# A change to a kernel

A Trainium2 kernel in Tile for eight cores. Each change is traced through the code before it is run; then its result is given, and at the end why.

## The inputs

From the reference program:

~~~python
D_MODEL = 2048
BATCH = 1
SEQ = 256
DEPTH = 2
CHUNK = 64
N_MIXERS = 4
HEAD_DIM = 128
MIX_HEADS = D_MODEL // HEAD_DIM
DIFF_QK_DIM = HEAD_DIM // 2
Q_BLOCK = 128
N_BUCKETS = 32
BUCKET_MAX_DIST = 128
GMLP_WIDTH = D_MODEL
GMLP_BLOCK = 128
GMLP_GROUPS = MIX_HEADS
SWA_WINDOW = 128
SWA_WINDOW_CHUNKS = SWA_WINDOW // CHUNK
SWA_KV_HEADS = MIX_HEADS // 4
SSM_WIDTH = D_MODEL // 2
SSM_GROUP = 16
SSM_GROUPS = SSM_WIDTH // SSM_GROUP
SSM_STATE = 64
MEM_LEN = 256
MEM_HEADS = 4
MEM_WIDTH = MEM_HEADS * HEAD_DIM
FFN_HIDDEN = ((8 * D_MODEL // 3 + 255) // 256) * 256
A_PROJ = 2 * MIX_HEADS * 2 * DIFF_QK_DIM + MIX_HEADS * HEAD_DIM
A_OUT = MIX_HEADS * HEAD_DIM
B_PROJ = 2 * GMLP_WIDTH
B_OUT = GMLP_WIDTH
C_PROJ = (MIX_HEADS + 2 * SWA_KV_HEADS) * HEAD_DIM
C_OUT = MIX_HEADS * HEAD_DIM
D_PROJ = SSM_WIDTH
D_OUT = SSM_WIDTH
EPS = 1e-6
kernel_name = 'hybrid_chunk_causal_trunk'
~~~

The reference program's inputs, by name, type and shape, before any split over the cores:

~~~text
x: bfloat16 [1, 256, 2048]
mem: bfloat16 [1, 256, 2048]
rel_bias: bfloat16 [32, 16]
norm_mix_g: bfloat16 [2, 2048]
norm_mem_g: bfloat16 [2, 2048]
norm_ffn_g: bfloat16 [2, 2048]
mem_w_kv: bfloat16 [2, 2048, 1024]
mem_q_norm_g: bfloat16 [2, 128]
mem_k_norm_g: bfloat16 [2, 128]
ffn_w_gate: bfloat16 [2, 2048, 5632]
ffn_w_up: bfloat16 [2, 2048, 5632]
ffn_w_down: bfloat16 [2, 5632, 2048]
a_w_in: bfloat16 [1, 2048, 6656]
a_w_out: bfloat16 [1, 2560, 2048]
a_q_norm_g: bfloat16 [1, 64]
a_k_norm_g: bfloat16 [1, 64]
a_lambda_q1: bfloat16 [1, 64]
a_lambda_k1: bfloat16 [1, 64]
a_lambda_q2: bfloat16 [1, 64]
a_lambda_k2: bfloat16 [1, 64]
a_subln_g: bfloat16 [1, 128]
b_w_in: bfloat16 [1, 2048, 4608]
b_w_out: bfloat16 [1, 2560, 2048]
b_ln_g: bfloat16 [1, 2048]
b_ln_b: bfloat16 [1, 2048]
b_w_s: bfloat16 [1, 16, 128, 128]
b_b_s: bfloat16 [1, 16, 128]
c_w_in: bfloat16 [0, 2048, 3584]
c_w_out: bfloat16 [0, 2560, 2048]
c_q_norm_g: bfloat16 [0, 128]
c_k_norm_g: bfloat16 [0, 128]
c_sinks: bfloat16 [0, 16]
d_w_in: bfloat16 [0, 2048, 1536]
d_w_out: bfloat16 [0, 1536, 2048]
d_lambda_re: bfloat16 [0, 64, 64]
d_lambda_im: bfloat16 [0, 64, 64]
d_log_dt: bfloat16 [0, 64]
d_B_re: bfloat16 [0, 64, 64, 16]
d_B_im: bfloat16 [0, 64, 64, 16]
d_C_re: bfloat16 [0, 64, 16, 64]
d_C_im: bfloat16 [0, 64, 16, 64]
d_D: bfloat16 [0, 64, 16]
d_glu_w: bfloat16 [0, 1024, 2048]
d_glu_b: bfloat16 [0, 2048]
~~~

## The kernel

This version passes the check below.

~~~python
import numpy as np
import ml_dtypes
from contextlib import ExitStack
from concourse import mybir
import concourse.bass as bass
BF = mybir.dt.bfloat16
F32 = mybir.dt.float32
AF = mybir.ActivationFunctionType
ALU = mybir.AluOpType
AX = mybir.AxisListType
A8 = ("core_a", "core_b", "hbm")
EPS = 1e-6
T = 128
D = 2048
HID = 704
PAYO = 320
PAYX = 272
UNIT = 3072
RING = 11
NB4 = 13
def input_shard_spec():
    return {
        "mem_w_kv": (None, None, A8),
        "norm_ffn_g": (None, A8),
        "ffn_w_gate": (None, None, A8),
        "ffn_w_up": (None, None, A8),
        "ffn_w_down": (None, A8, None),
        "a_w_out": (None, None, A8),
        "b_w_out": (None, None, A8),
        "b_w_s": (None, A8, None, None),
        "b_b_s": (None, A8, None),
        "b_ln_g": (None, A8),
        "b_ln_b": (None, A8),
        "rel_bias": (None, A8),
    }
def _buckets():
    edges = [8, 12, 16, 23, 32, 46, 64, 91]
    res = []
    for rel in range(-255, 129):
        n = abs(rel)
        b = n if n < 8 else 7 + sum(n >= e for e in edges)
        res.append(b + (16 if rel > 0 else 0))
    return res
def kernel(tc, ins, outs):
    with ExitStack() as es:
        _body(tc, tc.nc, ins, outs, es)
def _body(tc, nc, ins, outs, es):
    G = [list(range(8))]
    pid = nc.partition_id()
    bf = ml_dtypes.bfloat16
    PE, ACT, DVE, POOL, SP = nc.tensor, nc.scalar, nc.vector, nc.gpsimd, nc.sync
    cst = np.zeros((128, 256), dtype=np.float32)
    cst[:, 0:128] = np.eye(128)
    cst[:, 128:256] = np.eye(128)[::-1]
    c_bf = nc.inline_tensor(cst.astype(bf), name="cmat")
    oh = np.zeros((32, 384), dtype=np.float32)
    for i, b in enumerate(_buckets()):
        oh[b, i] = 1.0
    c_oh = nc.inline_tensor(oh.astype(bf), name="onehot")
    cp = es.enter_context(tc.sbuf_pool(name="const", bufs=1))
    wp = es.enter_context(tc.sbuf_pool(name="w", bufs=1))
    ap = es.enter_context(tc.sbuf_pool(name="act", bufs=1))
    xp = es.enter_context(tc.sbuf_pool(name="xch", bufs=1))
    big = es.enter_context(tc.sbuf_pool(name="big", bufs=NB4))
    resp = es.enter_context(tc.sbuf_pool(name="res", bufs=6))
    pm = es.enter_context(tc.psum_pool(name="pm", bufs=6))
    pt = es.enter_context(tc.psum_pool(name="pt", bufs=2))
    dp = es.enter_context(tc.tile_pool(name="dram", bufs=1, space=bass.MemoryType.DRAM))
    def mmt(name="mm"):
        return pm.tile([128, 512], F32, name=name, tag="mm")
    def tpt(name="tp"):
        return pt.tile([128, 512], F32, name=name, tag="tp")
    def tptb(name="tpb"):
        return pt.tile([128, 1024], BF, name=name, tag="tp")
    def b4(name, shape=(128, D), dt=BF):
        return big.tile(list(shape), dt, name=name, tag="b4")
    def rtile(name, shape=(128, 2, 128)):
        return resp.tile(list(shape), F32, name=name, tag="res")
    def at(shape, dt, name, **kw):
        return ap.tile(list(shape), dt, name=name, **kw)
    def ct(shape, dt, name):
        return cp.tile(list(shape), dt, name=name)
    o_all = [xp.tile([128, 8, PAYO], BF, name=f"oall{h}") for h in range(2)]
    x_all = [xp.tile([128, 8, PAYX], BF, name=f"xall{h}") for h in range(2)]
    rec = [[xp.tile([128, 8, 128], BF, name=f"rec{h}{j}") for j in range(2)] for h in range(2)]
    st_all = [xp.tile([128, 8, 2], F32, name=f"st{h}") for h in range(2)]
    f_all = [t[:].rearrange("p r f -> p (r f)")[:, 0:2048].rearrange("p (r f) -> p r f", r=8) for t in o_all]
    shared = [t[:] for t in o_all + x_all + st_all + rec[0] + rec[1]]
    cc = es.enter_context(tc.collective(replica_groups=G, shared_outs=shared, sems=28))
    sems = list(cc.sems)
    es.enter_context(tc.manual_schedule())
    def allgather(dst, src):
        s = sems.pop(0)
        inc = cc.remote_dma_broadcast_einops(dst, src, remote_sem=s, repeat="R p f -> S p R f")
        cc.wait_inc(s, inc, acquire=[dst])
    def alltoall(dst, src):
        s = sems.pop(0)
        inc = cc.remote_dma_broadcast_einops(dst[:], src, remote_sem=s, rearrange="R p S f -> S p R f")
        cc.wait_inc(s, inc, acquire=[dst[:]])
    hist = []
    sync_dep = mybir.DependencyInfo(mybir.DependencyClass.Sync, mybir.DependencyReason.DATA)
    flight = {"n": 3}
    def wdma(out, in_, limit=True, gate=None):
        i = SP.dma_start(out=out, in_=in_).ins
        n = flight["n"]
        if limit and len(hist) >= n:
            tc.add_manual_dep(i, hist[-n].name, sync_dep, reason="bound the weight queue")
        if gate is not None:
            tc.add_manual_dep(i, gate.name, sync_dep, reason="let the exchange go first")
        hist.append(i)
    def unit(name):
        return wp.tile([128, UNIT], BF, name=name, tag="ring", bufs=RING)
    def load_in(src, nblk, plan, name, limit):
        v = src[:, 0:nblk * 2048].rearrange("(k p) (s c) -> p k s c", p=128, s=nblk)
        tiles, used, where = {}, {}, {}
        for u, s, a, b in plan:
            if u not in tiles:
                tiles[u], used[u] = unit(name), 0
            t, o = tiles[u], used[u]
            wdma(t[:, o * 256:(o + b - a) * 256].rearrange("p (k c) -> p k c", c=256),
                 v[:, a:b, s, bass.ds(pid * 256, 256)], limit)
            for k in range(a, b):
                where[k, s] = (t, (o + k - a) * 256)
            used[u] += b - a
            yield u, s
        def get(k, s):
            t, o = where[k, s]
            return t[:, o:o + 256]
        yield get
    def load_x(src, nblk, t, limit):
        wdma(t[:], src[:, nblk * 2048:].rearrange("(k p) c -> p k c", p=128)[:, :, bass.ds((pid // 2) * 128, 128)], limit)
    def load_out(src, name, limit=True):
        r = []
        v = src.rearrange("(k p) c -> p k c", p=128)
        for q in range(2):
            t = unit(name)
            tv = t[:, 0:2560].rearrange("p (k c) -> p k c", c=256)
            wdma(tv, v[:, q * 10:q * 10 + 10, :], limit)
            r += [tv[:, k, :] for k in range(10)]
        return r
    def load_gu(l, grp, res):
        h0, h1 = ((0, 384), (384, 704))[grp]
        w = h1 - h0
        g = ins["ffn_w_gate"][l].rearrange("(k p) c -> p k c", p=128)
        u = ins["ffn_w_up"][l].rearrange("(k p) c -> p k c", p=128)
        in_b4 = l == 1 and grp == 1
        k = 0
        while k < 16:
            n = min(3 if in_b4 else 4, 16 - k)
            t = b4(f"gub{l}") if in_b4 else unit(f"gu{l}")
            tv = t[:, 0:n * 2 * w].rearrange("p (k c) -> p k c", c=2 * w)
            wdma(tv[:, :, 0:w], g[:, k:k + n, h0:h1])
            wdma(tv[:, :, w:2 * w], u[:, k:k + n, h0:h1])
            res += [tv[:, q, :] for q in range(n)]
            k += n
            yield
    def load_down(l, gate=None):
        r = []
        s = ins["ffn_w_down"][l]
        for q in range(6):
            t = b4(f"wd{l}_{q}")
            if q == 5:
                POOL.memset(t[64:128, :], 0.0)
                wdma(t[0:64, :], s[640:704, :])
            else:
                wdma(t[:], s[q * 128:(q + 1) * 128, :], True, gate if q == 0 else None)
            r.append(t)
        return r
    xt, mt, wkv = [None, None], [None, None], [None, None]
    hT, hL, memT = [None] * 2, [None] * 2, [None] * 2
    wg, wl = [None] * 2, [None] * 2
    kshape = (128, 16, 128)
    xt[0] = b4("xt0")
    SP.dma_start(out=xt[0][:], in_=ins["x"][0, 0:128, :])
    cmat = ct([128, 256], BF, "cmat_sb")
    ACT.dma_start(out=cmat[:], in_=c_bf[:, :])
    rowsA = ct([64, 128], BF, "rowsA")
    ACT.dma_start(out=rowsA[0:32, :], in_=ins["norm_mix_g"].rearrange("l (o p) -> (l o) p", p=128))
    ACT.dma_start(out=rowsA[32:64, :], in_=ins["norm_mem_g"].rearrange("l (o p) -> (l o) p", p=128))
    ident = cmat[:, 0:128]
    jflip = cmat[:, 128:256]
    R_MEM, R_F, R_Q, R_K, R_SUB, R_MQ, R_MK, R_BS = 32, 0, 4, 5, 6, 7, 9, 11
    rowsB = ct([32, 128], BF, "rowsB")
    DVE.memset(rowsB[:], 0.0)
    lv = ct([1, 4, 64], BF, "lv")
    rb = ct([32, 2], BF, "rb")
    ohs = at([32, 384], BF, "ohs", tag="m1", bufs=5)
    small = []
    def sm(out, in_):
        small.append((out, in_))
    for r, k in ((R_Q, "a_q_norm_g"), (R_K, "a_k_norm_g")):
        sm(rowsB[r:r + 1, :].rearrange("p (a b) -> p a b", a=2), ins[k][0:1, :].unsqueeze(1).to_broadcast([1, 2, 64]))
    sm(rowsB[R_SUB:R_SUB + 1, :], ins["a_subln_g"][0:1, :])
    sm(rowsB[R_MQ:R_MQ + 2, :], ins["mem_q_norm_g"][:, :])
    sm(rowsB[R_MK:R_MK + 2, :], ins["mem_k_norm_g"][:, :])
    sm(rowsB[R_BS:R_BS + 2, :], ins["b_b_s"][0, :, :])
    sm(rowsB[R_F:R_F + 4, :], ins["norm_ffn_g"].rearrange("l (o p) -> (l o) p", p=128))
    sm(rb[:], ins["rel_bias"][:, :])
    sm(ohs[:], c_oh[:, :])
    for i, k in enumerate(("a_lambda_q1", "a_lambda_q2", "a_lambda_k1", "a_lambda_k2")):
        sm(lv[:, i, :], ins[k][0:1, :])
    def smalls(n):
        for _ in range(n):
            if small:
                o, i = small.pop(0)
                POOL.dma_start(out=o, in_=i)
    w0 = []
    for h in range(2):
        mt[h] = b4(f"mt{h}")
    wkv[0] = b4("wkv0", kshape)
    hT[0], hL[0] = b4("hT0", kshape), b4("hL0", kshape)
    memT[0], memT[1] = b4("memT0", kshape), b4("memT1", kshape)
    wg[0], wl[0] = b4("wg0", kshape), b4("wl0", kshape)
    wx0 = b4("wx0", kshape)
    xt[1] = b4("xt1")
    hT[1], hL[1] = b4("hT1", kshape), b4("hL1", kshape)
    wkv[1] = b4("wkv1", kshape)
    wg[1], wl[1] = b4("wg1", kshape), b4("wl1", kshape)
    def load_kv(l):
        wdma(wkv[l][:], ins["mem_w_kv"][l].rearrange("(k p) c -> p k c", p=128), False)
    smalls(14)
    plan0 = [(0, 0, 0, 4), (0, 1, 0, 4), (0, 2, 0, 4), (1, 0, 4, 8), (1, 1, 4, 8), (1, 2, 4, 8),
             (2, 0, 8, 16), (3, 1, 8, 16), (2, 2, 8, 12), (3, 2, 12, 16)]
    for r in load_in(ins["a_w_in"][0], 3, plan0, "win0", False):
        if r == (0, 2):
            SP.dma_start(out=xt[1][:], in_=ins["x"][0, 128:256, :])
        if r == (1, 2):
            SP.dma_start(out=mt[0][:], in_=ins["mem"][0, 0:128, :])
            SP.dma_start(out=mt[1][:], in_=ins["mem"][0, 128:256, :])
            load_kv(0)
        w0 = r
    load_x(ins["a_w_in"][0], 3, wx0, False)
    load_kv(1)
    epst = ct([128, 1], F32, "epst")
    DVE.memset(epst[:], EPS)
    mhalf = ct([128, 2], F32, "mhalf")
    DVE.memset(mhalf[:], -0.5)
    ones_b = ct([128, 128], BF, "ones_b")
    DVE.memset(ones_b[:], 1.0)
    ones_f = ct([128, 128], F32, "ones_f")
    DVE.memset(ones_f[:], 1.0)
    identf = ct([128, 128], F32, "identf")
    actb = [at([128, 6, 128], BF, f"actb{i}") for i in range(2)]
    for t in actb:
        POOL.memset(t[64:128, 5, :], 0.0)
    gvA = ct([128, 64], F32, "gvA")
    gm1 = ct([128, 2], F32, "gm1")
    gv = ct([128, 32], F32, "gv")
    gder = ct([128, 5], F32, "gder")
    def prep_a():
        DVE.tensor_copy(identf[:], ident)
        gp = tptb("gpa")
        PE.transpose(gp[:, 0:64], rowsA[:], ident[0:64, 0:64])
        DVE.tensor_copy(gvA[:], gp[:, 0:64])
    nlam = ct([128, 1], F32, "nlam")
    bias = [ct([128, 256], BF, f"bias{h}") for h in range(2)]
    bdr = dp.tile([2, 384], BF, name="bdr")
    bvec = at([2, 384], BF, "bvec", tag="m1", bufs=5)
    def prep_b():
        gp = tptb("gpb")
        PE.transpose(gp[:, 0:32], rowsB[:], ident[0:32, 0:32])
        bp = tpt("bp")
        PE.matmul(bp[0:2, 0:384], lhsT=rb[:], rhs=ohs[:], start=True, stop=True)
        DVE.tensor_copy(gv[:], gp[:, 0:32])
        ACT.activation(bvec[:], bp[0:2, 0:384], AF.Copy)
        DVE.tensor_copy(gm1[:], gvA[:, bass.ds(pid * 2 + 16, 2)])
        DVE.memset(gder[:], 0.0)
        DVE.tensor_scalar(gder[0:64, 0:1], gv[0:64, R_Q:R_Q + 1], 0.125, None, ALU.mult)
        DVE.tensor_scalar(gder[64:128, 1:2], gv[64:128, R_Q:R_Q + 1], 0.125, None, ALU.mult)
        DVE.tensor_scalar(gder[:, 2:3], gv[:, R_SUB:R_SUB + 1], 0.8, None, ALU.mult)
        DVE.tensor_scalar(gder[:, 3:5], gv[:, R_MQ:R_MQ + 2], 128.0 ** -0.5, None, ALU.mult)
    def prep_l():
        lprod = at([1, 2, 64], F32, "lprod", tag="m1", bufs=5)
        DVE.tensor_tensor(lprod[:], lv[:, 0:2, :], lv[:, 2:4, :], ALU.mult)
        lsum = at([1, 2], F32, "lsum")
        DVE.tensor_reduce(lsum[:], lprod[:], AX.X, ALU.add)
        lexp = at([1, 2], F32, "lexp")
        ACT.activation(lexp[:], lsum[:], AF.Exp)
        nlam1 = at([1, 1], F32, "nlam1")
        DVE.scalar_tensor_tensor(nlam1[:], lexp[:, 1:2], -0.2, lexp[:, 0:1], ALU.add, ALU.subtract)
        return nlam1
    def prep_c(nlam1):
        nlp = tpt("nlp")
        PE.matmul(nlp[:, 0:1], lhsT=ones_f[0:1, :], rhs=nlam1[:], start=True, stop=True)
        DVE.tensor_copy(nlam[:], nlp[:, 0:1])
    def bias_dma():
        SP.dma_start(out=bdr[:], in_=bvec[:])
        for h in range(2):
            src = bdr[h:h + 1, 0:256]
            SP.dma_start(out=bias[h][:], in_=bass.AP(src.tensor, src.offset, [[1, 128], [1, 256]]))
    def bias_mask():
        for h in range(2):
            POOL.memset(bias[h][64:128, 192:256], -1e30)
    def rstd_act(dst, src, scale):
        ACT.activation(dst, src, AF.Ln, scale=scale, bias=epst[:, 0:1])
        ACT.activation(dst, dst, AF.Exp, scale=-0.5)
    kvt, qzt = b4("kvt", (128, 4, 256), F32), b4("qzt", (128, 2, 2, 2, 128), F32)
    kT = [kvt[:, h, :].rearrange("p (a t) -> p a t", a=2) for h in range(2)]
    vv = [kvt[:, 2 + h, :] for h in range(2)]
    qz = [qzt[:, h] for h in range(2)]
    qx = [ct([128, 128], F32, f"qx{h}") for h in range(2)]
    toff = (pid % 2) * 64
    def tok_rstd(src, junk):
        ss = at([128, 1], F32, "ss", bufs=2)
        ACT.activation(junk, src, AF.Square, accum_out=ss[:])
        rs = at([128, 1], F32, "rs0", bufs=4)
        rstd_act(rs[:], ss[:], 1.0 / D)
        return rs
    rsx, rsm = [None, None], [None, None]
    def x_trans(h):
        rsx[h] = tok_rstd(xt[h][:], hL[h][:].rearrange("p k t -> p (k t)"))
        tps = []
        for g in range(2):
            ps = tptb("xtp")
            for k in range(8):
                PE.transpose(ps[:, k * 128:(k + 1) * 128], xt[h][:, (g * 8 + k) * 128:(g * 8 + k + 1) * 128], ident)
            tps.append(ps)
        pieces = []
        for q in range(4):
            g, o = q // 2, (q % 2) * 512
            xg = at([128, 4, 128], F32, "xgt", tag="t2", bufs=4)
            sl_ = slice(q * 4, q * 4 + 4)
            DVE.tensor_tensor(xg[:], tps[g][:, o:o + 512].rearrange("p (k t) -> p k t", t=128),
                              gvA[:, sl_].unsqueeze(2).to_broadcast([128, 4, 128]), ALU.mult)
            ACT.activation(hT[h][:, sl_, :], xg[:], AF.Copy)
            pieces.append((xg, sl_))
        for xg, sl_ in pieces:
            (DVE, POOL)[h].tensor_tensor(hL[h][:, sl_, :], xg[:], hT[h][:, sl_, :], ALU.subtract)
    ps_q, ps_v = [None, None], []
    def in_mm(h, ks):
        if ps_q[h] is None:
            ps_q[h] = mmt("qk")
            ps_v.append(mmt("vx"))
        pv = ps_v[h][:, 0:256]
        for src, lo in ((hT, 0), (hL, 1)):
            for k in ks:
                f, e = k == 0 and lo == 0, k == 15 and lo == 1
                PE.matmul(ps_q[h][:, 0:256], lhsT=src[h][:, k, :], rhs=w0(k, 0), start=f, stop=False)
                PE.matmul(ps_q[h][:, 256:512], lhsT=src[h][:, k, :], rhs=w0(k, 1), start=False, stop=e)
                if lo == 0:
                    PE.matmul(pv, lhsT=src[h][:, k, :], rhs=w0(k, 2), start=f, stop=k == 15)
    def in_mmx(h):
        for src in (hT, hL):
            for k in range(16):
                PE.matmul(ps_v[h][:, 256:384], lhsT=src[h][:, k, :], rhs=wx0[:, k, :],
                          start=src is hT and k == 0, stop=src is hL and k == 15)
    def in_norm(h):
        rs = rsx[h]
        ps1 = ps_q[h]
        sq = at([128, 512], F32, "sqq", tag="ft", bufs=3)
        ss = at([128, 8], F32, "ss9", bufs=2)
        ACT.activation(sq[:], ps1[:], AF.Square, scale=rs[:, 0:1])
        DVE.tensor_reduce(ss[:], sq[:].rearrange("p (g d) -> p g d", d=64), AX.X, ALU.add)
        r8 = at([128, 8], F32, "r9", bufs=2)
        rstd_act(r8[:], ss[:], 1.0 / 64)
        DVE.tensor_scalar(r8[:], r8[:], rs[:, 0:1], None, ALU.mult)
        qn = at([128, 512], F32, "qn", tag="ft", bufs=3)
        DVE.tensor_tensor(qn[:].rearrange("p (g d) -> p g d", d=64),
                          ps1[:].rearrange("p (g d) -> p g d", d=64),
                          r8[:].unsqueeze(2).to_broadcast([128, 8, 64]), ALU.mult)
        ACT.activation(vv[h], ps_v[h][:, 0:256], AF.Copy, scale=rs[:, 0:1])
        return qn
    def in_qt(h, qn):
        tp = tpt("qkt")
        for b in range(4):
            PE.transpose(tp[:, b * 128:(b + 1) * 128], qn[:, b * 128:(b + 1) * 128], identf[:])
        ACT.activation(kvt[:, h, :], tp[:, 256:512], AF.Copy, scale=gv[:, R_K:R_K + 1])
        for i in range(2):
            DVE.tensor_scalar(qz[h][:, :, i, :], tp[:, 0:256].rearrange("p (a t) -> p a t", t=128),
                              gder[:, i:i + 1], None, ALU.mult)
    def inx_norm(h):
        px = ps_v[h][:, 256:384]
        qn = at([128, 128], F32, "qnx", tag="m1", bufs=5)
        ss = at([128, 1], F32, "ssx", bufs=2)
        ACT.activation(qn[:], px, AF.Square, scale=rsx[h][:, 0:1], accum_out=ss[:])
        rstd_act(ss[:], ss[:], 1.0 / 128)
        DVE.tensor_scalar(qn[:], px, rsx[h][:, 0:1], ss[:, 0:1], ALU.mult, ALU.mult)
        return qn
    def qx_t(l, h, qn):
        tx = tpt("qxt")
        PE.transpose(tx[:, 0:128], qn[:], identf[:])
        DVE.tensor_scalar(qx[h][:], tx[:, 0:128], gder[:, 3 + l:4 + l], None, ALU.mult)
    def mem_sq(h):
        rsm[h] = tok_rstd(mt[h][:], (wg, wl)[h][0][:].rearrange("p k t -> p (k t)"))
    def mem_trans(h):
        for g in range(2):
            ps = tptb("mtp")
            for k in range(8):
                PE.transpose(ps[:, k * 128:(k + 1) * 128], mt[h][:, (g * 8 + k) * 128:(g * 8 + k + 1) * 128], ident)
            dst = memT[h][:, g * 8:(g + 1) * 8, :].rearrange("p k t -> p (k t)")
            DVE.tensor_copy(dst, ps[:])
    def mem_w(l, engs, qs=range(4), cpool=False):
        c = R_MEM + 16 * l
        for q in qs:
            sl_ = slice(q * 4, q * 4 + 4)
            wf = at([128, 4, 128], F32, "wf", tag="wf", bufs=2)
            eng = engs[q % 2]
            eng.tensor_tensor(wf[:], wkv[l][:, sl_, :], gvA[:, c + q * 4:c + q * 4 + 4].unsqueeze(2).to_broadcast([128, 4, 128]), ALU.mult)
            if cpool:
                POOL.tensor_copy(wg[l][:, sl_, :], wf[:])
            else:
                ACT.activation(wg[l][:, sl_, :], wf[:], AF.Copy)
            eng.tensor_tensor(wl[l][:, sl_, :], wf[:], wg[l][:, sl_, :], ALU.subtract)
    kv_dst = {0: [[x_all[0][:, :, 0:128], x_all[1][:, :, 0:128]], [x_all[0][:, :, 128:256], x_all[1][:, :, 128:256]]],
              1: [[rec[h][j][:] for j in range(2)] for h in range(2)]}
    ps_kv = [None, None]
    def mem_mm(l):
        ps_kv[l] = mmt("kvp")
        for w in (wg[l], wl[l]):
            for k in range(16):
                for h in range(2):
                    PE.matmul(ps_kv[l][:, h * 128:(h + 1) * 128], lhsT=memT[h][:, k, :], rhs=w[:, k, :],
                              start=w is wg[l] and k == 0 and h == 0, stop=w is wl[l] and k == 15 and h == 1)
    def mem_send(l):
        pf = at([128, 256], F32, "kvf", tag="m1", bufs=5)
        ph = at([128, 256], BF, "kvh")
        pl = at([128, 256], BF, "kvl")
        for h in range(2):
            DVE.tensor_scalar(pf[:, h * 128:(h + 1) * 128], ps_kv[l][:, h * 128:(h + 1) * 128], rsm[h][:, 0:1], None, ALU.mult)
        ACT.activation(ph[:], pf[:], AF.Copy)
        DVE.tensor_tensor(pl[:], pf[:], ph[:], ALU.subtract)
        if l == 0:
            allgather(x_all[0][:, :, 0:256], ph[:])
            allgather(x_all[1][:, :, 0:256], pl[:])
        else:
            for h in range(2):
                allgather(rec[h][0][:], ph[:, h * 128:(h + 1) * 128])
                allgather(rec[h][1][:], pl[:, h * 128:(h + 1) * 128])
    kmT = [ct([128, 256], F32, f"kmT{l}") for l in range(2)]
    vm = [ct([128, 256], F32, f"vm{l}") for l in range(2)]
    def mem_post(l):
        ksl = at([128, 2, 128], F32, "ksl", tag="m1", bufs=5)
        sq = at([128, 256], F32, "sqm", tag="ft", bufs=3)
        ss = at([128, 2], F32, "ssm")
        vml = vm[l][:].rearrange("p (h d) -> p h d", h=2)
        sel = lambda h, j, off: kv_dst[l][h][j][:, bass.ds((pid // 2) + off, 1), :].rearrange("p o d -> p (o d)")
        for h in range(2):
            DVE.tensor_tensor(ksl[:, h, :], sel(h, 0, 0), sel(h, 1, 0), ALU.add)
        DVE.tensor_tensor(sq[:], ksl[:].rearrange("p h d -> p (h d)"), ksl[:].rearrange("p h d -> p (h d)"), ALU.mult)
        DVE.tensor_reduce(ss[:], sq[:].rearrange("p (h d) -> p h d", h=2), AX.X, ALU.add)
        rstd_act(ss[:], ss[:], 1.0 / 128)
        for h in range(2):
            DVE.tensor_tensor(vml[:, h, :], sel(h, 0, 4), sel(h, 1, 4), ALU.add)
        kn = at([128, 2, 128], F32, "kn", tag="m1", bufs=5)
        DVE.tensor_tensor(kn[:], ksl[:], ss[:].unsqueeze(2).to_broadcast([128, 2, 128]), ALU.mult)
        return kn
    def mem_kt(l, kn):
        tp = tpt("kmt")
        for h in range(2):
            PE.transpose(tp[:, h * 128:(h + 1) * 128], kn[:, h, :], identf[:])
        DVE.tensor_scalar(kmT[l][:], tp[:, 0:256], gv[:, R_MK + l:R_MK + l + 1], None, ALU.mult)
    def cross_s(l, h):
        s = mmt("cs")
        PE.matmul(s[:, 0:256], lhsT=qx[h][:], rhs=kmT[l][:], start=True, stop=True)
        nm = at([128, 1], F32, "cnm", bufs=2)
        DVE.tensor_reduce(nm[:], s[:, 0:256], AX.X, ALU.max, negate=True)
        e = at([128, 256], F32, "ce", tag="m1", bufs=5)
        sm_ = at([128, 1], F32, "csm", bufs=2)
        ACT.activation(e[:], s[:, 0:256], AF.Exp, bias=nm[:, 0:1], accum_out=sm_[:])
        DVE.reciprocal(sm_[:], sm_[:])
        DVE.tensor_scalar(e[:], e[:], sm_[:, 0:1], None, ALU.mult)
        return e
    def cross_t(e):
        tp = tpt("cpt")
        for b in range(2):
            PE.transpose(tp[:, b * 128:(b + 1) * 128], e[:, b * 128:(b + 1) * 128], identf[:])
        pT = at([128, 256], F32, "cpT", tag="m1", bufs=5)
        ACT.activation(pT[:], tp[:, 0:256], AF.Copy)
        return pT
    def cross_o(l, pT, pay):
        o = mmt("co")
        for b in range(2):
            PE.matmul(o[:, 0:128], lhsT=vm[l][:, b * 128:(b + 1) * 128], rhs=pT[:, b * 128:(b + 1) * 128], start=(b == 0), stop=(b == 1))
        DVE.tensor_copy(pay[:, 256:320], o[:, bass.ds(toff, 64)])
    def attn_s(h, hd):
        nk = h + 1
        W = nk * 128
        s = mmt("as")
        sv = s[:, 0:2 * W].rearrange("p (i k) -> p i k", i=2)
        PE.matmul(sv, lhsT=jflip, rhs=bias[hd][:, 256 - W:256].unsqueeze(1).to_broadcast([128, 2, W]), start=True, stop=False)
        for i in range(2):
            for b in range(nk):
                PE.matmul(sv[:, i, b * 128:(b + 1) * 128], lhsT=qz[h][:, hd, i, :], rhs=kT[b][:, hd, :],
                          start=False, stop=(i == 1 and b == nk - 1))
        nm = at([128, 2], F32, "anm", bufs=2)
        sm_ = at([128, 2], F32, "asm", bufs=2)
        e = at([128, 2, 256], F32, "ae", tag="t2", bufs=4)
        DVE.tensor_reduce(nm[:], sv, AX.X, ALU.max, negate=True)
        for i in range(2):
            ACT.activation(e[:, i, 0:W], sv[:, i, :], AF.Exp, bias=nm[:, i:i + 1], accum_out=sm_[:, i:i + 1])
        return e, sm_
    def attn_c(h, hd, e, sm_):
        W = (h + 1) * 128
        DVE.reciprocal(sm_[:], sm_[:])
        DVE.tensor_scalar(e[:, 1, 0:W], e[:, 1, 0:W], sm_[:, 1:2], nlam[:, 0:1], ALU.mult, ALU.mult)
        DVE.scalar_tensor_tensor(e[:, 0, 0:W], e[:, 0, 0:W], sm_[:, 0:1], e[:, 1, 0:W], ALU.mult, ALU.add)
    def attn_t(h, hd, e, aT):
        W = (h + 1) * 128
        tp = tpt("atp")
        for b in range(h + 1):
            PE.transpose(tp[:, b * 128:(b + 1) * 128], e[:, 0, b * 128:(b + 1) * 128], identf[:])
        ACT.activation(aT[:, hd, 0:h + 1, :], tp[:, 0:W].rearrange("p (b t) -> p b t", t=128), AF.Copy)
    def attn_o(h, aT):
        o = mmt("ao")
        for hd in range(2):
            for b in range(h + 1):
                PE.matmul(o[:, hd * 128:(hd + 1) * 128], lhsT=vv[b][:, hd * 128:(hd + 1) * 128], rhs=aT[:, hd, b, :],
                          start=(b == 0), stop=(b == h))
        sq = at([128, 256], BF, "aosq")
        ACT.activation(sq[:], o[:, 0:256], AF.Square)
        return o, sq
    def attn_n(h, o, sq, pay):
        PE.matmul(o[:, 256:512], lhsT=ones_b[:], rhs=sq[:], start=True, stop=True)
        r = at([128, 256], F32, "aor", tag="ft", bufs=3)
        rstd_act(r[:], o[:, 256:512], 1.0 / 128)
        DVE.scalar_tensor_tensor(pay[:, 0:256], o[:, 0:256], gder[:, 2:3], r[:], ALU.mult, ALU.mult)
    xres = []
    def own_x():
        for h in range(2):
            ps = tptb("xop")
            for j in range(2):
                PE.transpose(ps[:, j * 128:(j + 1) * 128], xo[:, h, j * 128:(j + 1) * 128], ident)
            t = rtile(f"xres{h}")
            ACT.activation(t[:].rearrange("p j t -> p (j t)"), ps[:, 0:256], AF.Copy)
            xres.append(t)
    x1, x2 = [None, None], [None, None]
    def send_x(xn, g, dst):
        pay = at([128, PAYX], BF, "xpay", bufs=2)
        sq = at([128, 2, 128], BF, "xsq", bufs=2)
        ACT.activation(sq[:], xn[:], AF.Square)
        DVE.tensor_tensor(pay[:, 0:256].rearrange("p (j t) -> p j t", j=2), xn[:],
                          g.unsqueeze(2).to_broadcast([128, 2, 128]), ALU.mult)
        DVE.memset(pay[:, 258:PAYX], 0.0)
        def fin():
            ps = tpt("xst")
            for j in range(2):
                PE.matmul(ps[:, 0:1], lhsT=sq[:, j, :], rhs=ones_b[:, 0:1], start=(j == 0), stop=(j == 1))
            DVE.tensor_copy(pay[:, 256:257], ps[:, 0:1])
            i = DVE.tensor_tensor(pay[:, 257:258], ps[:, 0:1], pay[:, 256:257], ALU.subtract)
            allgather(dst[:], pay[:])
            return i.ins
        return fin
    def recv_rstd(src):
        ss = at([128, 1], F32, "rss", bufs=2)
        DVE.tensor_reduce(ss[:], src[:, :, 256:258], AX.XY, ALU.add)
        rs = at([128, 1], F32, "rrs", bufs=4)
        POOL.tensor_scalar(ss[:], ss[:], 1.0 / D, EPS, ALU.mult, ALU.add)
        POOL.tensor_tensor(rs[:], ss[:], mhalf[:, 0:1], ALU.pow)
        return rs
    def outproj(h, w, res):
        oa = o_all[h]
        x1[h] = rtile("x1")
        ps = mmt("op")
        for j in range(2):
            for k in range(20):
                rhs = oa[:, k // 2, (k % 2) * 128:(k % 2) * 128 + 128] if k < 16 else oa[:, 2 * (k - 16):2 * (k - 16) + 2, 256:320]
                PE.matmul(ps[:, j * 128:j * 128 + 128], lhsT=w[k][:, j * 128:(j + 1) * 128], rhs=rhs, start=(k == 0), stop=(k == 19))
            DVE.tensor_tensor(x1[h][:, j, :], ps[:, j * 128:j * 128 + 128], res[:, j, :], ALU.add)
    rsbt = [None, None]
    def up_rs(h):
        rs = recv_rstd(x_all[h])
        dg = at([128, 128], F32, "dg")
        DVE.tensor_scalar(dg[:], identf[:], rs[:, 0:1], None, ALU.mult)
        return dg
    def up_rb(h, dg):
        rp = tpt("rsbp")
        PE.matmul(rp[:, 0:128], lhsT=ones_f[:], rhs=dg[:], start=True, stop=True)
        rsbt[h] = at([128, 128], F32, "rsb", bufs=2)
        ACT.activation(rsbt[h][:], rp[:, 0:128], AF.Copy)
    def ffn(l, h, wgu, wdn):
        xa = x_all[h]
        act = actb[h]
        dg = up_rs(h)
        rhs = lambda k: xa[:, k // 2, (k % 2) * 128:(k % 2) * 128 + 128]
        rsb4 = lambda n, p0=0, p1=128: rsbt[h][p0:p1, :].unsqueeze(1).to_broadcast([p1 - p0, n, 128])
        pv = lambda ps, n: ps[:, 0:n * 128].rearrange("p (n t) -> p n t", t=128)
        def tiles(w, ps, cols):
            n = len(cols)
            for i in range(16 * n):
                k, q = i // n, i % n
                PE.matmul(ps[:, q * 128:(q + 1) * 128], lhsT=w[k][:, cols[q]:cols[q] + 128], rhs=rhs(k),
                          start=(i == 0), stop=(i == 16 * n - 1))
                if i % 16 == 15:
                    yield
        for grp in range(2):
            pg, pu = mmt("pg"), mmt("pu")
            n = (3, 2)[grp]
            w = wgu[grp]
            yield from tiles(w, pg, [0, 128, 256])
            if grp == 0:
                up_rb(h, dg)
            yield from tiles(w, pu, [384 + q * 128 for q in range(n)])
            sl = at([128, 3, 128], F32, "sl", tag="m1", bufs=5)
            us = at([128, 3, 128], F32, "us", tag="m1", bufs=5)
            gs = at([128, 3, 128], F32, "gs", tag="ft", bufs=3)
            DVE.tensor_tensor(gs[:], pv(pg, 3), rsb4(3), ALU.mult)
            ACT.activation(sl[:], gs[:], AF.Silu)
            if grp == 0:
                DVE.tensor_tensor(us[:], pv(pu, 3), rsb4(3), ALU.mult)
                DVE.tensor_tensor(act[:, 0:3, :], sl[:], us[:], ALU.mult)
            else:
                DVE.tensor_copy(us[0:64, 0, :], gs[64:128, 2, :])
                DVE.tensor_tensor(us[64:128, 0:2, :], pv(pu, 2)[0:64], rsb4(2, 0, 64), ALU.mult)
                DVE.tensor_tensor(us[0:64, 1:3, :], pv(pu, 2)[64:128], rsb4(2, 64, 128), ALU.mult)
                DVE.tensor_tensor(act[:, 3:5, :], sl[:, 0:2, :], us[:, 0:2, :], ALU.mult)
                DVE.tensor_tensor(act[0:64, 5, :], sl[0:64, 2, :], us[0:64, 2, :], ALU.mult)
            yield
        for j in range(2):
            pay = at([128, 8, 128], BF, "dpay", tag="t2", bufs=4)
            for half in range(2):
                ps = mmt("dn")
                if l == 0:
                    for q in range(4):
                        c0 = (half * 4 + q) * 256 + j * 128
                        for k in range(6):
                            PE.matmul(ps[:, q * 128:(q + 1) * 128], lhsT=wdn[k][:, c0:c0 + 128], rhs=act[:, k, :], start=(k == 0), stop=(k == 5))
                else:
                    for k in range(6):
                        wv = wdn[k][:].rearrange("p (s c) -> p s c", s=8)[:, half * 4:half * 4 + 4, j * 128:(j + 1) * 128]
                        PE.matmul(ps[:].rearrange("p (s c) -> p s c", s=4), lhsT=act[:, k, :], rhs=wv, start=(k == 0), stop=(k == 5))
                dst = pay[:, half * 4:half * 4 + 4, :].rearrange("p s t -> p (s t)")
                if half == 0:
                    ACT.activation(dst, ps[:], AF.Copy)
                else:
                    DVE.tensor_copy(dst, ps[:])
                if half == 0:
                    yield
            alltoall(rec[h][j], pay[:])
            yield
    def sum_rec(h, j, res, dst):
        s_ = at([128, 128], F32, "rsum", bufs=2)
        DVE.tensor_reduce(s_[:], rec[h][j][:].rearrange("p r t -> p t r"), AX.X, ALU.add)
        DVE.tensor_tensor(dst, s_[:], res, ALU.add)
    wsT = ct([128, 2, 128], BF, "wsT")
    wsl = ct([128, 2, 128], BF, "wsl")
    lng = ct([128, 256], BF, "lng")
    lnb = ct([128, 256], BF, "lnb")
    def gmlp_load():
        SP.dma_start(out=wsl[:], in_=ins["b_w_s"][0].rearrange("g i j -> i g j"))
        SP.dma_start(out=lng[:], in_=ins["b_ln_g"][0:1, :].to_broadcast([128, 256]))
        SP.dma_start(out=lnb[:], in_=ins["b_ln_b"][0:1, :].to_broadcast([128, 256]))
    def gmlp_prep():
        tp = tptb("wst")
        for g in range(2):
            PE.transpose(tp[:, g * 128:(g + 1) * 128], wsl[:, g, :], ident)
        DVE.tensor_copy(wsT[:].rearrange("p g t -> p (g t)"), tp[:, 0:256])
        DVE.memset(wsT[64:128, :, 0:64], 0.0)
    uu = [ct([128, 256], BF, f"uu{h}") for h in range(2)]
    vg = [ct([128, 256], F32, f"vg{h}") for h in range(2)]
    ps_u = [None, None]
    def in1_mm(h, w, wx, part):
        xa = x_all[h]
        lh = lambda k: xa[:, k // 2, (k % 2) * 128:(k % 2) * 128 + 128]
        if part == 0:
            ps_u[h] = (mmt("vx1"), mmt("uu"))
            ps1, ps2 = ps_u[h]
            for k in range(16):
                PE.matmul(ps1[:, 0:256], lhsT=lh(k), rhs=w(k, 1), start=(k == 0), stop=(k == 15))
        elif part == 1:
            ps1, ps2 = ps_u[h]
            for k in range(16):
                PE.matmul(ps1[:, 256:384], lhsT=lh(k), rhs=wx[:, k, :], start=(k == 0), stop=(k == 15))
        else:
            ps1, ps2 = ps_u[h]
            for k in range(16):
                PE.matmul(ps2[:, 0:256], lhsT=lh(k), rhs=w(k, 0), start=(k == 0), stop=(k == 15))
    def in1_v(h, rs):
        ACT.activation(vg[h][:], ps_u[h][0][:, 0:256], AF.Gelu, scale=rs[:, 0:1])
        bs = at([128, 6], F32, "bns", bufs=2)
        DVE.bn_stats(bs[:], vg[h][:])
        mv = at([128, 2], F32, "mv", bufs=2)
        DVE.bn_aggr(mv[:], bs[:])
        allgather(st_all[h][:], mv[:])
    def in1_u(h, rs):
        ACT.activation(uu[h][:], ps_u[h][1][:, 0:256], AF.Gelu, scale=rs[:, 0:1])
    def in1_q(h, rs):
        px = ps_u[h][0][:, 256:384]
        sq = at([128, 128], F32, "sqx1", tag="m1", bufs=5)
        ss = at([128, 1], F32, "ssx1", bufs=2)
        ACT.activation(sq[:], px, AF.Square, scale=rs[:, 0:1], accum_out=ss[:])
        POOL.tensor_scalar(ss[:], ss[:], 1.0 / 128, EPS, ALU.mult, ALU.add)
        POOL.tensor_tensor(ss[:], ss[:], mhalf[:, 0:1], ALU.pow)
        qn = at([128, 128], F32, "qn1", tag="m1", bufs=5)
        DVE.tensor_scalar(qn[:], px, ss[:, 0:1], rs[:, 0:1], ALU.mult, ALU.mult)
        return qn
    def gmlp_ln(h):
        st = st_all[h]
        mean = st[:, :, 0:1].rearrange("p r o -> p (r o)")
        var = st[:, :, 1:2].rearrange("p r o -> p (r o)")
        mu = at([128, 1], F32, "mu", bufs=2)
        DVE.tensor_reduce(mu[:], mean, AX.X, ALU.add)
        DVE.tensor_scalar(mu[:], mu[:], 0.125, None, ALU.mult)
        dv = at([128, 8], F32, "dv", bufs=2)
        DVE.tensor_scalar(dv[:], mean, mu[:, 0:1], None, ALU.subtract)
        DVE.tensor_tensor(dv[:], dv[:], dv[:], ALU.mult)
        DVE.tensor_tensor(dv[:], dv[:], var, ALU.add)
        vs = at([128, 1], F32, "vs", bufs=2)
        DVE.tensor_reduce(vs[:], dv[:], AX.X, ALU.add)
        POOL.tensor_scalar(vs[:], vs[:], 0.125, EPS, ALU.mult, ALU.add)
        POOL.tensor_tensor(vs[:], vs[:], mhalf[:, 0:1], ALU.pow)
        t1 = at([128, 256], F32, "gt1", tag="ft", bufs=3)
        DVE.scalar_tensor_tensor(t1[:], vg[h][:], mu[:, 0:1], lng[:], ALU.subtract, ALU.mult)
        vn = at([128, 256], BF, "vn")
        DVE.scalar_tensor_tensor(vn[:], t1[:], vs[:, 0:1], lnb[:], ALU.mult, ALU.add)
        return vn
    def gmlp_mm(h, vn):
        ps = mmt("gm")
        for g in range(2):
            PE.matmul(ps[:, g * 128:(g + 1) * 128], lhsT=wsT[:, g, :], rhs=vn[:, g * 128:(g + 1) * 128], start=True, stop=True)
        og = at([128, 256], BF, "og")
        for g in range(2):
            DVE.scalar_tensor_tensor(og[:, g * 128:(g + 1) * 128], ps[:, g * 128:(g + 1) * 128],
                                     gv[:, R_BS + g:R_BS + g + 1], uu[h][:, g * 128:(g + 1) * 128], ALU.add, ALU.mult)
        return og
    def gmlp_t(og, pay):
        tp = tptb("ogt")
        for g in range(2):
            PE.transpose(tp[:, g * 128:(g + 1) * 128], og[:, g * 128:(g + 1) * 128], ident)
        ACT.activation(pay[:, 0:256], tp[:, 0:256], AF.Copy)
    def opay():
        return at([128, PAYO], BF, "opay", bufs=2)
    def act_set(n):
        ACT.preload_act_table_set(n)
    def run(gen, n=99):
        for _ in range(n):
            if next(gen, "end") == "end":
                break
    def x2half(h):
        x2[h] = rtile("x2")
        for j in range(2):
            sum_rec(h, j, x1[h][:, j, :], x2[h][:, j, :])
        return send_x(x2[h], gm1[:, 0:2], x_all[h])
    EXPLN = "natural_log_exp_and_others"
    act_set(EXPLN)
    prep_a()
    x_trans(0)
    in_mm(0, range(0, 4))
    x_trans(1)
    in_mm(0, range(4, 8))
    mem_sq(0)
    mem_trans(0)
    in_mm(1, range(0, 4))
    mem_sq(1)
    mem_trans(1)
    prep_b()
    mem_w(0, (DVE, POOL))
    in_mm(1, range(4, 8))
    mem_mm(0)
    mem_send(0)
    load_kv(1)
    bias_dma()
    bias_mask()
    wout0 = load_out(ins["a_w_out"][0], "wout0", False)
    xo = at([128, 2, 256], BF, "xo", tag="m1", bufs=5)
    SP.dma_start(out=xo[:], in_=ins["x"][0, :, bass.ds(pid * 256, 256)].rearrange("(h t) c -> t h c", h=2))
    gmlp_load()
    wgu0 = [[], []]
    for grp in range(2):
        for _ in load_gu(0, grp, wgu0[grp]):
            pass
    in_mm(0, range(8, 16))
    qn = in_norm(0)
    nl1 = prep_l()
    in_mmx(0)
    qnx = inx_norm(0)
    in_mm(1, range(8, 10))
    prep_c(nl1)
    in_qt(0, qn)
    qx_t(0, 0, qnx)
    in_mm(1, range(10, 11))
    e00 = attn_s(0, 0)
    e01 = attn_s(0, 1)
    mem_w(1, (POOL, POOL), [0, 1, 2], True)
    kn = mem_post(0)
    attn_c(0, 0, *e00)
    attn_c(0, 1, *e01)
    in_mm(1, range(11, 14))
    mem_kt(0, kn)
    aT = at([128, 2, 2, 128], F32, "aT", tag="t2", bufs=4)
    attn_t(0, 0, e00[0], aT)
    attn_t(0, 1, e01[0], aT)
    ce = cross_s(0, 0)
    in_mm(1, range(14, 15))
    o0, sq0 = attn_o(0, aT)
    in_mm(1, range(15, 16))
    pT = cross_t(ce)
    pays = [opay(), opay()]
    attn_n(0, o0, sq0, pays[0])
    cross_o(0, pT, pays[0])
    allgather(o_all[0][:], pays[0][:])
    mem_w(1, (POOL, POOL), [3], True)
    own_x()
    qn = in_norm(1)
    in_mmx(1)
    qnx = inx_norm(1)
    mem_mm(1)
    outproj(0, wout0, xres[0])
    finA = send_x(x1[0], gv[:, R_F:R_F + 2], x_all[0])
    in_qt(1, qn)
    gateA = finA()
    qx_t(0, 1, qnx)
    mem_send(1)
    e10 = attn_s(1, 0)
    e11 = attn_s(1, 1)
    ce = cross_s(0, 1)
    attn_c(1, 0, *e10)
    attn_c(1, 1, *e11)
    kn1 = mem_post(1)
    aT = at([128, 2, 2, 128], F32, "aT", tag="t2", bufs=4)
    flight["n"] = 2
    wdn0 = load_down(0, gateA)
    fA = ffn(0, 0, wgu0, wdn0)
    run(fA, 1)
    attn_t(1, 0, e10[0], aT)
    attn_t(1, 1, e11[0], aT)
    pT = cross_t(ce)
    run(fA, 1)
    o1, sq1 = attn_o(1, aT)
    cross_o(0, pT, pays[1])
    run(fA, 1)
    attn_n(1, o1, sq1, pays[1])
    allgather(o_all[1][:], pays[1][:])
    act_set("silu_and_others")
    run(fA, 1)
    mem_kt(1, kn1)
    gmlp_prep()
    run(fA, 3)
    run(fA, 2)
    outproj(1, wout0, xres[1])
    finB = send_x(x1[1], gv[:, R_F:R_F + 2], x_all[1])
    run(fA, 3)
    finB()
    wx1 = b4("wx1", kshape)
    load_x(ins["b_w_in"][0], 2, wx1, True)
    plan1 = [(0, 1, 0, 8), (0, 1, 8, 12), (1, 1, 12, 16), (1, 0, 0, 8), (2, 0, 8, 16)]
    for r in load_in(ins["b_w_in"][0], 2, plan1, "win1", True):
        w1 = r
    wgu1 = [[], []]
    for _ in load_gu(1, 1, wgu1[1]):
        pass
    gen1 = load_gu(1, 0, wgu1[0])
    run(fA)
    fB = ffn(0, 1, wgu0, wdn0)
    run(fB, 4)
    def mixer1(h, fill, loads):
        fin = x2half(h)
        fill(2)
        fin()
        fill(1)
        loads(0)
        fill(2)
        act_set("gelu_and_others")
        rs = recv_rstd(x_all[h])
        in1_mm(h, w1, wx1, 0)
        in1_v(h, rs)
        in1_mm(h, w1, wx1, 1)
        qn = in1_q(h, rs)
        in1_mm(h, w1, wx1, 2)
        in1_u(h, rs)
        act_set("exp_and_others")
        qx_t(1, h, qn)
        fill(1)
        ce = cross_s(1, h)
        fill(1)
        pT = cross_t(ce)
        act_set("silu_and_others")
        vn = gmlp_ln(h)
        pay = opay()
        fill(1)
        cross_o(1, pT, pay)
        og = gmlp_mm(h, vn)
        fill(1)
        loads(1)
        gmlp_t(og, pay)
        allgather(o_all[h][:], pay[:])
        fill(2)
        outproj(h, late["wout1"], x2[h])
        fin = send_x(x1[h], gv[:, R_F + 2:R_F + 4], x_all[h])
        fill(1)
        fin()
        to_tok(h)
    xtok = [None, None]
    def to_tok(h):
        tp = tpt("xtk")
        for j in range(2):
            PE.transpose(tp[:, j * 128:(j + 1) * 128], x1[h][:, j, :], identf[:])
        xtok[h] = rtile("xtok", (128, 256))
        ACT.activation(xtok[h][:], tp[:, 0:256], AF.Copy)
    late = {}
    def load_late(part):
        if part == 0:
            late["wout1"] = load_out(ins["b_w_out"][0], "wout1")
            flight["n"] = 3
        for _ in range(2):
            next(gen1)
    mixer1(0, lambda n: run(fB, n), load_late)
    run(fB)
    wdn1 = load_down(1)
    fA = ffn(1, 0, wgu1, wdn1)
    run(fA, 4)
    mixer1(1, lambda n: run(fA, n), lambda p: None)
    run(fA)
    def final(h):
        fo = at([128, 256], BF, "fo", bufs=2)
        for j in range(2):
            sum_rec(h, j, xtok[h][:, j * 128:(j + 1) * 128], fo[:, j * 128:(j + 1) * 128])
        allgather(f_all[h], fo[:])
        SP.dma_start(out=outs[0][0, h * 128:(h + 1) * 128, :], in_=f_all[h].rearrange("p r f -> p (r f)"))
    fB = ffn(1, 1, wgu1, wdn1)
    run(fB, 7)
    final(0)
    run(fB)
    final(1)
~~~

## The check

Each version is built for the chip and then run in the instruction-level simulator with its race detector on. The run must end, and the outputs must be finite and agree with the reference within bounds. A version can fail by a data race, a semaphore race, a deadlock, NaN or inf, wrong values, a read of memory that it has not written, or a refusal by the build. The simulator fills memory that was never written with NaN and refuses most reads of bytes that still belong to an earlier tile. Tile gives a tile its slot at its first write; tiles of one tag take their slots in the order in which the code first writes them, while other ready work may be reordered; a deadlock over slots is found when the kernel is built.

## Change 1, to the kernel above

~~~diff
--- before.py
+++ after.py
@@ -216,8 +216,8 @@
     hT[1], hL[1] = b4("hT1", kshape), b4("hL1", kshape)
     wkv[1] = b4("wkv1", kshape)
     wg[1], wl[1] = b4("wg1", kshape), b4("wl1", kshape)
-    def load_kv(l):
-        wdma(wkv[l][:], ins["mem_w_kv"][l].rearrange("(k p) c -> p k c", p=128), False)
+    def load_kv(l, gate=None):
+        wdma(wkv[l][:], ins["mem_w_kv"][l].rearrange("(k p) c -> p k c", p=128), False, gate)
     smalls(14)
     plan0 = [(0, 0, 0, 4), (0, 1, 0, 4), (0, 2, 0, 4), (1, 0, 4, 8), (1, 1, 4, 8), (1, 2, 4, 8),
              (2, 0, 8, 16), (3, 1, 8, 16), (2, 2, 8, 12), (3, 2, 12, 16)]
@@ -402,7 +402,7 @@
                 ACT.activation(wg[l][:, sl_, :], wf[:], AF.Copy)
             eng.tensor_tensor(wl[l][:, sl_, :], wf[:], wg[l][:, sl_, :], ALU.subtract)
     kv_dst = {0: [[x_all[0][:, :, 0:128], x_all[1][:, :, 0:128]], [x_all[0][:, :, 128:256], x_all[1][:, :, 128:256]]],
-              1: [[rec[h][j][:] for j in range(2)] for h in range(2)]}
+              1: [[o_all[0][:, :, h * 128:h * 128 + 128], rec[1][h][:]] for h in range(2)]}
     ps_kv = [None, None]
     def mem_mm(l):
         ps_kv[l] = mmt("kvp")
@@ -418,14 +418,15 @@
         for h in range(2):
             DVE.tensor_scalar(pf[:, h * 128:(h + 1) * 128], ps_kv[l][:, h * 128:(h + 1) * 128], rsm[h][:, 0:1], None, ALU.mult)
         ACT.activation(ph[:], pf[:], AF.Copy)
-        DVE.tensor_tensor(pl[:], pf[:], ph[:], ALU.subtract)
+        i = DVE.tensor_tensor(pl[:], pf[:], ph[:], ALU.subtract)
         if l == 0:
             allgather(x_all[0][:, :, 0:256], ph[:])
             allgather(x_all[1][:, :, 0:256], pl[:])
         else:
+            allgather(o_all[0][:, :, 0:256], ph[:])
             for h in range(2):
-                allgather(rec[h][0][:], ph[:, h * 128:(h + 1) * 128])
-                allgather(rec[h][1][:], pl[:, h * 128:(h + 1) * 128])
+                allgather(rec[1][h][:], pl[:, h * 128:(h + 1) * 128])
+        return i.ins
     kmT = [ct([128, 256], F32, f"kmT{l}") for l in range(2)]
     vm = [ct([128, 256], F32, f"vm{l}") for l in range(2)]
     def mem_post(l):
@@ -435,12 +436,12 @@
         vml = vm[l][:].rearrange("p (h d) -> p h d", h=2)
         sel = lambda h, j, off: kv_dst[l][h][j][:, bass.ds((pid // 2) + off, 1), :].rearrange("p o d -> p (o d)")
         for h in range(2):
-            DVE.tensor_tensor(ksl[:, h, :], sel(h, 0, 0), sel(h, 1, 0), ALU.add)
-        DVE.tensor_tensor(sq[:], ksl[:].rearrange("p h d -> p (h d)"), ksl[:].rearrange("p h d -> p (h d)"), ALU.mult)
+            POOL.tensor_tensor(ksl[:, h, :], sel(h, 0, 0), sel(h, 1, 0), ALU.add)
+        POOL.tensor_tensor(sq[:], ksl[:].rearrange("p h d -> p (h d)"), ksl[:].rearrange("p h d -> p (h d)"), ALU.mult)
         DVE.tensor_reduce(ss[:], sq[:].rearrange("p (h d) -> p h d", h=2), AX.X, ALU.add)
         rstd_act(ss[:], ss[:], 1.0 / 128)
         for h in range(2):
-            DVE.tensor_tensor(vml[:, h, :], sel(h, 0, 4), sel(h, 1, 4), ALU.add)
+            POOL.tensor_tensor(vml[:, h, :], sel(h, 0, 4), sel(h, 1, 4), ALU.add)
         kn = at([128, 2, 128], F32, "kn", tag="m1", bufs=5)
         DVE.tensor_tensor(kn[:], ksl[:], ss[:].unsqueeze(2).to_broadcast([128, 2, 128]), ALU.mult)
         return kn
@@ -457,6 +458,8 @@
         e = at([128, 256], F32, "ce", tag="m1", bufs=5)
         sm_ = at([128, 1], F32, "csm", bufs=2)
         ACT.activation(e[:], s[:, 0:256], AF.Exp, bias=nm[:, 0:1], accum_out=sm_[:])
+        return e, sm_
+    def cross_n(e, sm_):
         DVE.reciprocal(sm_[:], sm_[:])
         DVE.tensor_scalar(e[:], e[:], sm_[:, 0:1], None, ALU.mult)
         return e
@@ -746,8 +749,9 @@
     mem_w(0, (DVE, POOL))
     in_mm(1, range(4, 8))
     mem_mm(0)
-    mem_send(0)
-    load_kv(1)
+    gate0 = mem_send(0)
+    nl1 = prep_l()
+    load_kv(1, gate0)
     bias_dma()
     bias_mask()
     wout0 = load_out(ins["a_w_out"][0], "wout0", False)
@@ -759,73 +763,70 @@
         for _ in load_gu(0, grp, wgu0[grp]):
             pass
     in_mm(0, range(8, 16))
+    prep_c(nl1)
+    in_mmx(0)
     qn = in_norm(0)
-    nl1 = prep_l()
-    in_mmx(0)
     qnx = inx_norm(0)
     in_mm(1, range(8, 10))
-    prep_c(nl1)
     in_qt(0, qn)
     qx_t(0, 0, qnx)
     in_mm(1, range(10, 11))
+    kn = mem_post(0)
     e00 = attn_s(0, 0)
     e01 = attn_s(0, 1)
-    mem_w(1, (POOL, POOL), [0, 1, 2], True)
-    kn = mem_post(0)
+    mem_w(1, (POOL, POOL), [0, 1], True)
+    mem_kt(0, kn)
+    in_mm(1, range(11, 12))
+    ce = cross_s(0, 0)
     attn_c(0, 0, *e00)
     attn_c(0, 1, *e01)
-    in_mm(1, range(11, 14))
-    mem_kt(0, kn)
+    ce = cross_n(*ce)
+    in_mm(1, range(12, 14))
     aT = at([128, 2, 2, 128], F32, "aT", tag="t2", bufs=4)
     attn_t(0, 0, e00[0], aT)
     attn_t(0, 1, e01[0], aT)
-    ce = cross_s(0, 0)
     in_mm(1, range(14, 15))
+    pT = cross_t(ce)
     o0, sq0 = attn_o(0, aT)
     in_mm(1, range(15, 16))
-    pT = cross_t(ce)
     pays = [opay(), opay()]
+    cross_o(0, pT, pays[0])
     attn_n(0, o0, sq0, pays[0])
-    cross_o(0, pT, pays[0])
     allgather(o_all[0][:], pays[0][:])
-    mem_w(1, (POOL, POOL), [3], True)
+    mem_w(1, (POOL, POOL), [2, 3], True)
     own_x()
+    in_mmx(1)
     qn = in_norm(1)
-    in_mmx(1)
     qnx = inx_norm(1)
-    mem_mm(1)
+    in_qt(1, qn)
+    qx_t(0, 1, qnx)
     outproj(0, wout0, xres[0])
-    finA = send_x(x1[0], gv[:, R_F:R_F + 2], x_all[0])
-    in_qt(1, qn)
-    gateA = finA()
-    qx_t(0, 1, qnx)
-    mem_send(1)
+    gateA = send_x(x1[0], gv[:, R_F:R_F + 2], x_all[0])()
     e10 = attn_s(1, 0)
     e11 = attn_s(1, 1)
     ce = cross_s(0, 1)
     attn_c(1, 0, *e10)
     attn_c(1, 1, *e11)
-    kn1 = mem_post(1)
-    aT = at([128, 2, 2, 128], F32, "aT", tag="t2", bufs=4)
+    ce = cross_n(*ce)
     flight["n"] = 2
     wdn0 = load_down(0, gateA)
     fA = ffn(0, 0, wgu0, wdn0)
-    run(fA, 1)
-    attn_t(1, 0, e10[0], aT)
+    run(fA, 4)
+    attn_t(1, 0, e10[0], aT := at([128, 2, 2, 128], F32, "aT", tag="t2", bufs=4))
     attn_t(1, 1, e11[0], aT)
     pT = cross_t(ce)
     run(fA, 1)
     o1, sq1 = attn_o(1, aT)
     cross_o(0, pT, pays[1])
-    run(fA, 1)
+    mem_mm(1)
     attn_n(1, o1, sq1, pays[1])
     allgather(o_all[1][:], pays[1][:])
+    mem_send(1)
+    kn1 = mem_post(1)
     act_set("silu_and_others")
-    run(fA, 1)
+    run(fA, 4)
     mem_kt(1, kn1)
     gmlp_prep()
-    run(fA, 3)
-    run(fA, 2)
     outproj(1, wout0, xres[1])
     finB = send_x(x1[1], gv[:, R_F:R_F + 2], x_all[1])
     run(fA, 3)
@@ -860,7 +861,7 @@
         act_set("exp_and_others")
         qx_t(1, h, qn)
         fill(1)
-        ce = cross_s(1, h)
+        ce = cross_n(*cross_s(1, h))
         fill(1)
         pT = cross_t(ce)
         act_set("silu_and_others")
~~~

### Trace

**Step 1. The hunks, in order.**
- `load_kv` gains `gate`, handed to `wdma`. It touches `wkv[1]` and the SP queue.
- `kv_dst[1]` becomes `o_all[0]` columns `h*128..h*128+128` plus `rec[1][h]`.
- `mem_send(1)` makes three exchanges instead of four, and returns its `pl` instruction.
- `mem_post` moves `ksl`, `sq` and `vml` from DVE to POOL.
- `cross_s` is split. `cross_n` normalises.
- `prep_l`, `prep_c`, `in_mmx`, `mem_post(0)`, `mem_kt(0)`, `cross_s(0, 0)` and `cross_o` move. `mem_w(1)` is split 0,1 / 2,3.
- `mem_mm(1)`, `mem_send(1)` and `mem_post(1)` move into `fA`. The second `aT` is made in a walrus.
- `mixer1` calls `cross_n(*cross_s(1, h))`.

**Step 2. Can `load_kv(1, gate0)` block SP for ever?** The gate is `pl` of `mem_send(0)`. It needs `ps_kv[0]`, hence `wkv[0]`, `mt`, and on PE `in_mm(1, range(4, 8))`, hence ring units 0 and 1. All these DMAs precede the gated one on SP. `bias_dma`, `wout0` and `xo` follow, and none feeds the gate. `wkv[1]` was already loaded once before `epst`, so the gated load rewrites equal bytes, and `mem_w(1)` comes after both. No cycle.

**Step 3. Do peers overwrite `o_all[0]` while `outproj(0)` reads it?** The write is `allgather(o_all[0][:, :, 0:256], ph[:])` on peer r. On r it needs `mem_mm(1)`, which PE reaches after `run(fA, 4)` and `run(fA, 1)`. The first three tiles of `fA` read `x_all[0]` for k = 0..15, which is the payload of all eight cores. Each payload comes from `send_x(x1[0], ...)()`, and `x1[0]` needs both j groups of twenty matmuls on that core's `o_all[0]`. TensorE matmuls complete in program order, as the Trainium skill's page on TensorE states. So peer r's send follows every core's last read, and the chain closes.

**Step 4. Does the next write to `o_all[0]` overtake `mem_post(1)`?** That write is the `allgather` in `mixer1(0)`. A peer needs this core's `st_all[0]`, sent after `in1_v`, whose scale `rs` comes from `POOL.tensor_tensor(rs[:], ...)`. That sits behind the `vml` adds on POOL, with many earlier exchanges between. `cross_o(1, ...)`, before this core's own payload, also reads `vm[1]`.

**Step 5. `x_all` after `mem_post(0)` on POOL.** Peers next write `x_all[0]` after `outproj(0)`, which needs this core's `pays[0]`. `cross_o` fills columns 256:320 from `vm[0]` and from `pT`, which goes back through `kmT[0]` to `ksl`. Both POOL reads feed the payload by data. `x_all[1]` is rewritten later still.

**Step 6. `rec[1][h]` after `mem_post(1)`.** It has no earlier writer. The next one is `alltoall(rec[h][j], pay[:])` of `ffn(0, 1)` on peers, which needs `x_all[1]` from this core's `finB()`.
- The `ksl` reads are ordered: DVE's `kn` waits for ACT's `rstd_act`, which needs `ss` from `sq` and `ksl`, and DVE then runs on to the `finB` payload.
- The `vml` adds (offset 4) feed nothing before `finB`; formerly they ran on DVE ahead of `kn`.
- Is there another order? The printed lines do not show which engine issues `remote_dma_broadcast_einops`, nor whether `cc` waits for receivers. If POOL issues it, the send is queued behind the adds. In time, peers still need an exchange, thirteen tiles of `fB` and a down projection before they write.

This order stays open in this step.

**Step 7. `b4`, thirteen slots.** After `in_mmx(1)` the live tiles are `kvt`, `qzt`, `memT0`, `memT1`, `wg1` and `wl1`: six. `load_down(0)` adds six, making twelve, before `mem_mm(1)` frees four. Then come `wx1` and six `gub1` tiles; `qzt` ends with `attn_s(1, 1)` and `kvt` with `attn_o(1, aT)`, so 6 + 1 + 6 = 13. Earlier, after `mem_mm(0)`, eight are live, and `kvt` and `qzt` make ten. It fits.

**Step 8. The other tags.**
- `m1` (5): first writes run `ohs`, `bvec`, `kvf`, `lprod`, `xo`; `ohs` dies in `prep_b` and `kvf` in `mem_send`. Later `xo`, `kn`, `ce`, `pT` peak at four. In `fA`, `kn1`, `sl` and `us` make three.
- `t2` (4): `e10`, `e11`, `aT`. `ft` (3): `qn` ends at `in_qt`; then `aor`, `sqm` and `gs` come in turn.
- `pm` (6): `pg`, `pu`, `ao`, `co` and `kvp` are five at `mem_mm(1)`. Before that, `qk1`, `vx1`, two `as` and `cs` are five.
- `pt` (2): every transpose tile is emptied by the reads that follow it.
- `rs0` (4): only four `tok_rstd` calls, so `rsm` survives until the late `mem_send(1)`.

**Step 9. PSUM bits.** `in_mmx` starts a group in the bank holding `vx`. The `pv` group is complete by then: `in_mm(0, range(8, 16))` precedes it, and for h = 1 the ranges 8–10, 10–11, 11–12, 12–14, 14–15, 15–16 cover k = 8..15. The skill's PSUM page says a start clears bits and keeps data, so the later `vv` copy reads right sums. `mem_mm(1)` between `attn_o` and `attn_n` uses its own bank.

**Step 10. Operands, names, tables.** The new POOL operands are all in SBUF: bf16 plus bf16 into fp32, then fp32. `sq` reads `ksl` on the same partitions, so each Q7 core reads only its own results. `pid` in a POOL access pattern is new; engines already use such expressions, and no printed rule bars it. `ce` passes through `cross_n` at all three places before `cross_t`. The walrus is a legal positional argument. `mem_post(1)` uses Ln and Exp before `act_set("silu_and_others")`; `fA` until then needs only Copy.

**Step 11. Semaphores and waiting across cores.** Exchanges fall from 28 to 27, each popping its own semaphore. `mem_post(1)` waits for peers whose sends need only this core's `x_all[0]` payload, already issued. `mem_post(0)` likewise waits only on `mem_send(0)`. No circular wait appears.

**Step 12. Weighing.** No certain fault appears. The riskiest new access is `POOL.tensor_tensor(vml[:, h, :], ...)` on `rec[1][h]` against the peers' later `alltoall`. Its order is left open in step 6; a data race is the likeliest failure. The reuse of `o_all[0]` is closed by PE order behind the `x_all[0]` reads in `fA`. The forecast is a pass.

Verdict before the run: it passes the check (chance of passing: 71 in 100).

### Result

The version passed the check.

## Why change 1 passed

A near version failed with a data race:

~~~text
concourse.bass_interp.WorkerRaceCondition: Worker process crashed during simulation: 1 (exit code 1), 2 (exit code 1), 3 (exit code 1), 4 (exit code 1), 5 (exit code 1), 7 (exit code 1), 8 (exit code 1)
Worker 1 raised bass_rust.RaceCondition: Multi-core race on rec00_131: prior op issued by core 5, current op issued by core 5 (detected on core 0)
WRITE(rec00_131) without proper synchronization with prior op WRITE(rec00_131) that updates collective_5_88 to 6, but this WRITE only waited on collective_5_88 >= 0.
[cut]
~~~

From that version to this one:

~~~diff
--- before.py
+++ after.py
@@ -403,5 +403,5 @@
             eng.tensor_tensor(wl[l][:, sl_, :], wf[:], wg[l][:, sl_, :], ALU.subtract)
     kv_dst = {0: [[x_all[0][:, :, 0:128], x_all[1][:, :, 0:128]], [x_all[0][:, :, 128:256], x_all[1][:, :, 128:256]]],
-              1: [[rec[h][j][:] for j in range(2)] for h in range(2)]}
+              1: [[o_all[0][:, :, h * 128:h * 128 + 128], rec[1][h][:]] for h in range(2)]}
     ps_kv = [None, None]
     def mem_mm(l):
@@ -424,7 +424,7 @@
             allgather(x_all[1][:, :, 0:256], pl[:])
         else:
+            allgather(o_all[0][:, :, 0:256], ph[:])
             for h in range(2):
-                allgather(rec[h][0][:], ph[:, h * 128:(h + 1) * 128])
-                allgather(rec[h][1][:], pl[:, h * 128:(h + 1) * 128])
+                allgather(rec[1][h][:], pl[:, h * 128:(h + 1) * 128])
         return i.ins
     kmT = [ct([128, 256], F32, f"kmT{l}") for l in range(2)]
~~~

In the near version `mem_send(1)`, now late inside `fA`, still pushes to `rec[0][0]`. The next writer there is the `alltoall(rec[h][j], pay[:])` of `ffn(0, 0)`. On a sending core nothing received in between proves that the first push has landed: `o_all[1]` is sent before `mem_send(1)`, and the `x_all[1]` payloads of `finB()` are first read in `fB`. `cc.wait_inc` here only declares that a semaphore will gain a count: it holds no engine, and the same core's own later accesses to the acquired buffer wait for that count. The message shows two writes to `rec00` by core 5, detected on core 0. Three lines write `rec[0][0]` in that version: this `allgather` and the `alltoall`s of `ffn(0, 0)` and `ffn(1, 0)`. Both `alltoall`s stand unchanged in the version that passed, so the `allgather` is one of the reported pair, and the next writer is the `alltoall` of `ffn(0, 0)`. The earlier kernel was protected because `mem_post(1)` preceded the `o_all[1]` send, which `outproj(1, ...)` reads before those `alltoall`s.

Here the high half goes to `o_all[0][:, :, 0:256]` and the low half to `rec[1][h]`.
- `o_all[0]`: its first push landed before a peer's `outproj(0)`, whose result returns in `x_all[0]`, which `fA` reads before `mem_mm(1)` on PE.
- `rec[1][h]`: the next push is in `ffn(0, 1)`, which reads `x_all[1]`. A peer's payload follows `mem_kt(1, kn1)` on PE, then `outproj(1, ...)`; `kn1` comes from `ksl`, which waited for `rec[1][h]`.

On a chip. No chip run of this version is shown, and a pass in the simulator leaves that open.

The trace in hindsight. Steps 3 and 6 decided it: both chains are the real ones, through `x_all[0]` and through `finB`.

Step 6 is false in "thirteen tiles of fB": the groups yield 3+3 and 3+2, so eleven tiles; thirteen counts the two extra yields. Step 8 is false in "`xo`, `kn`, `ce`, `pT` peak at four": `mem_kt(0, kn)` stands before `cross_s(0, 0)`, so in program order at most three are live. Step 7 miscounts in "`kvt` and `qzt` make ten": `in_mmx(0)` ends `hT0` and `hL0` before `kvt` is first written, so those two make eight, and `wg1` and `wl1` then make ten; it still fits.

The pass shows that the detector accepts the POOL `vml` reads of `rec[1][h]`, the doubt kept open in steps 6 and 12. Step 6's remark about POOL issuing the send was a guess.

To carry over. When an exchange is moved later and shares a buffer with another exchange, check that each sender has received something that depends on the first push having landed before it issues the second; a declared count holds the receiver's own accesses, not another core's send.
